# Rescheduling of the delta-rule steps over the slots of a head: decay, convolution, SiLU and output stages

A Trainium2 kernel in raw Bass, reviewed for correctness before it was run.

## The reference

~~~python
import math
import jax, jax.numpy as jnp
from jax import lax
import numpy as np
D_MODEL = 2048
BATCH = 1
SEQ = 256
DEPTH = 1
HEAD_DIM = 128
MOBA_HEADS = 8
MOBA_WIDTH = MOBA_HEADS * HEAD_DIM
MOBA_BLOCK = 256
MOBA_TOPK = 3
MOBA_Q_CHUNK = 16
DN_HEADS = 8
DN_WIDTH = DN_HEADS * HEAD_DIM
DN_CONV = 4
DN_CHUNK = 64
NORM_EPS = 1e-6
IN_SPLITS = (MOBA_WIDTH, MOBA_WIDTH, MOBA_WIDTH, MOBA_WIDTH,
             3 * DN_WIDTH, DN_WIDTH,
             DN_HEADS, DN_HEADS,
             D_MODEL, D_MODEL)
IN_WIDTH = sum(IN_SPLITS)
kernel_name = "moba_gated_deltanet_hybrid"
def rms_norm(x, gain):
    xf = x.astype(jnp.float32)
    y = xf * lax.rsqrt(jnp.mean(xf * xf, axis=-1, keepdims=True) + NORM_EPS)
    return (y * gain.astype(jnp.float32)).astype(x.dtype)
def l2_normalize(x):
    return x * lax.rsqrt(jnp.sum(x * x, axis=-1, keepdims=True) + NORM_EPS)
def alibi_slopes(n_heads):
    return jnp.exp2(-8.0 * jnp.arange(1, n_heads + 1, dtype=jnp.float32) / n_heads)
def moba_attention(q, k, v):
    b, s, nh, dh = q.shape
    q = jnp.swapaxes(q, 1, 2) * dh ** -0.5
    k = jnp.swapaxes(k, 1, 2)
    v = jnp.swapaxes(v, 1, 2)
    n_blk = -(-s // MOBA_BLOCK)
    pad = n_blk * MOBA_BLOCK - s
    k = jnp.pad(k, ((0, 0), (0, 0), (0, pad), (0, 0)))
    v = jnp.pad(v, ((0, 0), (0, 0), (0, pad), (0, 0)))
    kb = k.reshape(b, nh, n_blk, MOBA_BLOCK, dh)
    vb = v.reshape(b, nh, n_blk, MOBA_BLOCK, dh)
    slopes = alibi_slopes(nh)[None, :, None, None]
    n_top = min(MOBA_TOPK, n_blk - 1)
    n_chunk = s // MOBA_Q_CHUNK
    cq = MOBA_Q_CHUNK
    qc = q.reshape(b, nh, n_chunk, cq, dh).transpose(2, 0, 1, 3, 4)
    starts = jnp.arange(n_chunk, dtype=jnp.int32) * cq
    offs_blk = jnp.arange(MOBA_BLOCK, dtype=jnp.int32)
    bi = jnp.arange(b)[:, None, None]
    hi = jnp.arange(nh)[None, :, None]
    if n_top > 0:
        k_mean = jnp.mean(kb.astype(jnp.float32), axis=3)
        gate = jnp.einsum('bhsd,bhnd->bhsn', q.astype(jnp.float32), k_mean)
        q_blk = jnp.arange(s, dtype=jnp.int32) // MOBA_BLOCK
        past = jnp.arange(n_blk, dtype=jnp.int32)[None, :] < q_blk[:, None]
        gate = jnp.where(past, gate, -jnp.inf)
        _, top_idx = lax.top_k(gate, n_top)
        top_valid = top_idx < q_blk[:, None]
        idx_c = top_idx.reshape(b, nh, n_chunk, cq, n_top).transpose(2, 0, 1, 3, 4)
        valid_c = top_valid.reshape(b, nh, n_chunk, cq, n_top).transpose(2, 0, 1, 3, 4)
        xs = (qc, starts, idx_c, valid_c)
    else:
        xs = (qc, starts)
    def chunk_fn(args):
        qi, start = args[0], args[1]
        t = start + jnp.arange(cq, dtype=jnp.int32)
        blk = start // MOBA_BLOCK
        ko = lax.dynamic_index_in_dim(kb, blk, axis=2, keepdims=False)
        vo = lax.dynamic_index_in_dim(vb, blk, axis=2, keepdims=False)
        pos_o = blk * MOBA_BLOCK + offs_blk
        dist_o = (t[:, None] - pos_o[None, :]).astype(jnp.float32)
        lo = jnp.einsum('bhqd,bhkd->bhqk', qi, ko).astype(jnp.float32) - slopes * dist_o
        lo = jnp.where((pos_o[None, :] <= t[:, None])[None, None], lo, -jnp.inf)
        if n_top > 0:
            idx, valid = args[2], args[3]
            gidx = idx.reshape(b, nh, cq * n_top)
            kp = kb[bi, hi, gidx].reshape(b, nh, cq, n_top * MOBA_BLOCK, dh)
            vp = vb[bi, hi, gidx].reshape(b, nh, cq, n_top * MOBA_BLOCK, dh)
            pos_p = (idx[..., None] * MOBA_BLOCK + offs_blk).reshape(b, nh, cq, n_top * MOBA_BLOCK)
            dist_p = (t[None, None, :, None] - pos_p).astype(jnp.float32)
            lp = jnp.einsum('bhqd,bhqkd->bhqk', qi, kp).astype(jnp.float32) - slopes * dist_p
            lp = jnp.where(jnp.repeat(valid, MOBA_BLOCK, axis=-1), lp, -jnp.inf)
            p = jax.nn.softmax(jnp.concatenate([lp, lo], axis=-1), axis=-1).astype(vb.dtype)
            n_p = n_top * MOBA_BLOCK
            out = (jnp.einsum('bhqk,bhqkd->bhqd', p[..., :n_p], vp)
                   + jnp.einsum('bhqk,bhkd->bhqd', p[..., n_p:], vo))
        else:
            p = jax.nn.softmax(lo, axis=-1).astype(vb.dtype)
            out = jnp.einsum('bhqk,bhkd->bhqd', p, vo)
        return out
    out = lax.map(chunk_fn, xs)
    return out.transpose(1, 0, 3, 2, 4).reshape(b, s, nh * dh)
def short_conv(u, w):
    c = u.shape[-1]
    y = lax.conv_general_dilated(u, w[:, None, :].astype(u.dtype), window_strides=(1,),
                                 padding=[(DN_CONV - 1, 0)],
                                 dimension_numbers=('NWC', 'WIO', 'NWC'),
                                 feature_group_count=c)
    return jax.nn.silu(y)
def gated_delta_rule(q, k, v, g, beta):
    b, nh, s, dk = q.shape
    dv = v.shape[-1]
    c = DN_CHUNK
    n = s // c
    q = l2_normalize(q) * dk ** -0.5
    k = l2_normalize(k)
    q = q.reshape(b, nh, n, c, dk)
    k = k.reshape(b, nh, n, c, dk)
    v = v.reshape(b, nh, n, c, dv)
    g = jnp.cumsum(g.reshape(b, nh, n, c), axis=-1)
    beta = beta.reshape(b, nh, n, c)[..., None]
    kb = k * beta
    vb = v * beta
    causal = jnp.tril(jnp.ones((c, c), dtype=bool))
    strict = jnp.tril(jnp.ones((c, c), dtype=bool), -1)
    decay = jnp.exp(jnp.where(causal, g[..., :, None] - g[..., None, :], -jnp.inf))
    lower = jnp.where(strict, jnp.einsum('bhnid,bhnjd->bhnij', kb, k) * decay, 0.0)
    eye = jnp.eye(c, dtype=jnp.float32)
    tmat = lax.linalg.triangular_solve(eye + lower, jnp.broadcast_to(eye, lower.shape),
                                       left_side=True, lower=True, unit_diagonal=True)
    u = tmat @ vb
    w = tmat @ (kb * jnp.exp(g)[..., None])
    intra = jnp.where(causal, jnp.einsum('bhnid,bhnjd->bhnij', q, k) * decay, 0.0)
    def step(state, xs):
        qi, ki, ui, wi, gi, ai = xs
        v_new = ui - wi @ state
        out = (qi * jnp.exp(gi)[..., None]) @ state + ai @ v_new
        g_last = gi[..., -1:]
        state = (state * jnp.exp(g_last)[..., None]
                 + jnp.einsum('bhck,bhcv->bhkv', ki * jnp.exp(g_last - gi)[..., None], v_new))
        return state, out
    xs = tuple(jnp.moveaxis(t, 2, 0) for t in (q, k, u, w, g, intra))
    state0 = jnp.zeros((b, nh, dk, dv), jnp.float32)
    _, out = lax.scan(step, state0, xs)
    return jnp.moveaxis(out, 0, 2).reshape(b, nh, s, dv)
def hybrid_layer(x, norm_gain, w_in, conv_w, a_log, dt_bias, dn_norm_gain,
                 w_branch_a, w_branch_b, w_out):
    b, s, _ = x.shape
    f32 = jnp.float32
    h = rms_norm(x, norm_gain)
    cuts = np.cumsum(IN_SPLITS)[:-1].tolist()
    aq, ak, av, az, bqkv, bz, bbeta, balpha, gate_a, gate_b = jnp.split(h @ w_in, cuts, axis=-1)
    to_heads = lambda t: t.reshape(b, s, -1, HEAD_DIM)
    ya = moba_attention(to_heads(aq), to_heads(ak), to_heads(av)) * jax.nn.silu(az)
    bqkv = short_conv(bqkv, conv_w)
    bq, bk, bv = jnp.split(bqkv, 3, axis=-1)
    to_bhsd = lambda t: t.reshape(b, s, DN_HEADS, HEAD_DIM).transpose(0, 2, 1, 3).astype(f32)
    g = -jnp.exp(a_log.astype(f32)) * jax.nn.softplus(balpha.astype(f32) + dt_bias.astype(f32))
    beta = jax.nn.sigmoid(bbeta.astype(f32))
    o = gated_delta_rule(to_bhsd(bq), to_bhsd(bk), to_bhsd(bv),
                         jnp.swapaxes(g, 1, 2), jnp.swapaxes(beta, 1, 2))
    o = rms_norm(o.transpose(0, 2, 1, 3), dn_norm_gain).astype(x.dtype) * jax.nn.silu(to_heads(bz))
    yb = o.reshape(b, s, DN_WIDTH)
    merged = (jax.nn.sigmoid(gate_a) * (ya @ w_branch_a)
              + jax.nn.sigmoid(gate_b) * (yb @ w_branch_b))
    return x + merged @ w_out
def setup_inputs(seed: int = 0) -> dict:
    key = jax.random.key(seed)
    ks = jax.random.split(key, 12)
    f32 = jnp.float32
    nrm = lambda k, shape, scale: jax.random.normal(k, shape, f32) * scale
    x = jax.random.normal(ks[0], (BATCH, SEQ, D_MODEL), f32)
    norm_gain = 1.0 + nrm(ks[1], (DEPTH, D_MODEL), 0.02)
    w_in = nrm(ks[2], (DEPTH, D_MODEL, IN_WIDTH), D_MODEL ** -0.5)
    conv_w = nrm(ks[3], (DEPTH, DN_CONV, 3 * DN_WIDTH), DN_CONV ** -0.5)
    a_log = jnp.log(jax.random.uniform(ks[4], (DEPTH, DN_HEADS), f32, 1.0, 16.0))
    dt = jnp.exp(jax.random.uniform(ks[5], (DEPTH, DN_HEADS), f32, math.log(1e-3), math.log(1e-1)))
    dt_bias = dt + jnp.log(-jnp.expm1(-dt))
    dn_norm_gain = 1.0 + nrm(ks[6], (DEPTH, HEAD_DIM), 0.02)
    w_branch_a = nrm(ks[7], (DEPTH, MOBA_WIDTH, D_MODEL), MOBA_WIDTH ** -0.5)
    w_branch_b = nrm(ks[8], (DEPTH, DN_WIDTH, D_MODEL), DN_WIDTH ** -0.5)
    w_out = nrm(ks[9], (DEPTH, D_MODEL, D_MODEL), D_MODEL ** -0.5)
    final_norm_gain = 1.0 + nrm(ks[10], (D_MODEL,), 0.02)
    return {"x": x, "norm_gain": norm_gain, "w_in": w_in, "conv_w": conv_w,
            "a_log": a_log, "dt_bias": dt_bias, "dn_norm_gain": dn_norm_gain,
            "w_branch_a": w_branch_a, "w_branch_b": w_branch_b, "w_out": w_out,
            "final_norm_gain": final_norm_gain}
def reference(x, norm_gain, w_in, conv_w, a_log, dt_bias, dn_norm_gain,
              w_branch_a, w_branch_b, w_out, final_norm_gain):
    for layer in range(DEPTH):
        x = hybrid_layer(x, norm_gain[layer], w_in[layer], conv_w[layer], a_log[layer],
                         dt_bias[layer], dn_norm_gain[layer], w_branch_a[layer],
                         w_branch_b[layer], w_out[layer])
    return rms_norm(x, final_norm_gain)
_drawn_inputs = setup_inputs
def setup_inputs(seed=0):
    import zlib
    import numpy as np
    out = dict(_drawn_inputs(seed))
    spreads = {}
    factors = {'norm_gain': 4.98, 'dn_norm_gain': 8.0, 'final_norm_gain': 2.866}
    for name, (base, spread) in spreads.items():
        noise = np.random.default_rng([zlib.crc32(name.encode()), seed]).standard_normal(out[name].shape)
        drawn = base * np.exp(spread * noise) if base else spread * noise
        out[name] = __import__('jax').numpy.asarray(drawn.astype(out[name].dtype))
    for name, factor in factors.items():
        out[name] = (out[name] * factor).astype(out[name].dtype)
    return out
~~~

## The kernel before

This version passed the check below.

Parts that the change does not touch are left out, as marked.

~~~python
from contextlib import ExitStack
import concourse.bass as bass
from concourse import mybir
ALU = mybir.AluOpType
ACT = mybir.ActivationFunctionType
AX_X = mybir.AxisListType.X
F32 = mybir.dt.float32
F32R = mybir.dt.float32r
P = 128
SEQ, D = 256, 2048
T = SEQ // P
KT = D // P
H = 8
W = H * P
CH = 512
OFF_A = 0
OFF_B = 4 * W
OFF_BETA = 8 * W
OFF_GATE = OFF_BETA + 2 * H
NG = 2 * D // CH
NC = D // CH
RING = 4
UK = 2
UNITS = 3 * KT // UK
SLOTS = 3 * KT
LEAD = 3
BU = H // UK
OU = KT // UK
FIRST_A = H * UNITS
FIRST_B = FIRST_A + NC * BU
FIRST_O = FIRST_B + NC * BU
LEVELS = 6
EPS = 1e-6
SCALE = float(P) ** -0.5
FAR = -1e30
C_CONV, C_G, C_CUM, C_BETA, C_REST, C_SLOPE, C_ALL = 0, 12, 14, 16, 18, 19, 20
XU = KT // UK
S_TURN, S_DEC, S_KK = 18, 20, 24
S_Y = [31, 35, 39, 43, 47, 51]
S_XY = [y + 1 for y in S_Y]
S_XT = [y - 1 for y in S_Y]
S_Y0, S_R1, S_Y1, S_O, S_YT = 53, 55, 57, 59, 63
Q00, Q01, K01, K00, Q11, K11 = range(6)
D01R, D00, D01, D11, D11R = range(5)
M_TURN, M_QK, M_EXP, M_PT, M_PV, M_YT = 34, 37, 40, 42, 44, 47
def build(nc, x, norm_gain, w_in, conv_w, a_log, dt_bias, dn_norm_gain, w_a, w_b, w_out,
          final_gain, out):
    ctx = ExitStack()
    with ctx:
        def sb(name, shape, dt=F32):
            return ctx.enter_context(nc.sbuf_tensor(name, shape, dt))
        def sem(name):
            return ctx.enter_context(nc.semaphore(name))
        w_raw = sb("w_raw", [P, RING, UK * CH])
        w_hi = sb("w_hi", [P, RING, UK * CH], F32R)
        w_lo = sb("w_lo", [P, RING, UK * CH], F32R)
        xt_hi = sb("xt_hi", [P, KT, SEQ], F32R)
        xt_lo = sb("xt_lo", [P, KT, SEQ], F32R)
        ya_hi = sb("ya_hi", [P, H, SEQ], F32R)
        ya_lo = sb("ya_lo", [P, H, SEQ], F32R)
        yb_hi = sb("yb_hi", [P, H, SEQ], F32R)
        yb_lo = sb("yb_lo", [P, H, SEQ], F32R)
        wba_parts = yb_hi[:, 0:2, :].rearrange("p a n -> p (a n)").rearrange("p (k e n) -> p k e n", k=KT, e=2)
        gate = sb("gate", [P, NG, T, CH])
        x_sb = gate[:, 0:NC, :, :].rearrange("p c t n -> p (c t n)").rearrange("p (t d) -> p t d", t=T)
        last = gate[:, NC + NC // 2, :, :]
# ... lines 67 to 75 left out
        causal_flip = sb("causal_flip", [P, P])
        later = sb("later", [P, P])
        later_flip = sb("later_flip", [P, P])
        earlier = sb("earlier", [P, P])
        neg1 = sb("neg1", [P, P])
        levels = sb("levels", [P, LEVELS, P])
# ... lines 82 to 86 left out
        tabs = sb("tabs", [P, H, C_ALL])
        hs = sb("hs", [P, C_ALL])
        ba = sb("ba", [P, T, 2 * H])
        sp = sb("sp", [P, 4, T, H])
# ... lines 91 to 103 left out
        qn = sb("qn", [P, T])
        decay = sb("decay", [P, 5, P])
        vb = sb("vb", [P, T, P])
        kk = sb("kk", [P, 6, P])
# ... lines 108 to 130 left out
        pj = [ctx.enter_context(nc.psum_tensor(f"pj{i}", [P, T, CH], F32)) for i in range(2)]
        dn_ps = ctx.enter_context(nc.psum_tensor("dn_ps", [P, 2 * CH], F32))
        mo_ps = ctx.enter_context(nc.psum_tensor("mo_ps", [P, 2 * CH], F32))
        A, B = dn_ps[:, 0:CH], dn_ps[:, CH:2 * CH]
        C, E = mo_ps[:, 0:CH], mo_ps[:, CH:2 * CH]
# ... lines 136 to 274 left out
        def _(pool):
# ... lines 276 to 281 left out
            pool.memset(half[:, 2:4], 0.5).then_inc(const_step, 1)
            pool.memset(later[:, :], 0.0).then_inc(const_step, 1)
            pool.wait_ge(const_step, 5)
            pool.affine_select(out=later_flip[:, :], in_=later[:, :], compare_op=ALU.is_ge, fill=FAR, base=1 - P,
# ... lines 286 to 319 left out
            pool.wait_ge(const_step, done)
            pool.tensor_tensor(neg1[:, :], ident[:, :], own[:, 0, :], ALU.subtract).then_inc(const_step, 1)
            for n in range(LEVELS):
                wider = own[:, n + 1, :] if n + 1 < LEVELS else ones[:, :]
                pool.tensor_tensor(levels[:, n, :], wider, own[:, n, :], ALU.subtract).then_inc(const_step, 1)
            done += 1 + LEVELS
            pool.wait_ge(const_step, done)
# ... lines 327 to 343 left out
            def head(h, first):
                if not first:
                    output_norm(h - 1)
                if not first:
                    pool.wait_ge(conv_step, 12 * h)
                    pool.wait_ge(sm_ready, h)
                    pool.wait_ge(dsub_ready, 5 * h)
                    pool.wait_ge(weight_ready, h)
                row = tabs[:, bass.ds(h, 1), :]
                pool.tensor_copy(hs[:, 0:C_G], row[:, :, 0:C_G].rearrange("p a c -> p (a c)")).then_inc(taps_ready, 1)
                if first:
                    pool.wait_ge(tabs_ready, 9)
                pool.tensor_copy(hs[:, C_G:C_ALL], row[:, :, C_G:C_ALL].rearrange("p a c -> p (a c)")).then_inc(hs_ready, 1)
                pool.wait_ge(dn_z_ready, h + 1)
                pool.tensor_tensor(dn_z[:, :, :], dn_z[:, :, :],
# ... lines 359 to 371 left out
                for t, part in ((0, causal), (1, lower)):
                    pool.tensor_tensor(xf[:, t, :], v[:, :], part[:, :], ALU.mult).then_inc(xf_ready, 1)
            pool.wait_ge(rx_mean, 1)
            inv_sqrt(rx[:, 4:6], rx[:, 2:4], T).then_inc(rx_ready, 1)
# ... lines 376 to 389 left out
            for t in range(T):
                pool.wait_ge(f_mean, t + 1)
                inv_sqrt(fr[:, 2, t:t + 1], fr[:, 1, t:t + 1], 1).then_inc(fr_ready, 1)
        @block.tensor
        def _(pe):
            def keep_busy(n):
# ... lines 396 to 431 left out
            def first_unit():
# ... lines 433 to 437 left out
                for k in range(UK):
                    if k == 0:
                        pe.wait_ge(first_lo, 1)
                    else:
                        pe.wait_ge(lo_ready, 1)
                    pe.wait_ge(xt_lo_ready, k + 1)
                    for t in range(T):
                        tok = slice(t * P, (t + 1) * P)
                        cs = slice(k * CH, (k + 1) * CH)
                        pe.matmul(pj[0][:, t, :], xt_hi[:, k, tok], w_hi[:, 0, cs], start=(k == 0), stop=False)
                        pe.matmul(pj[0][:, t, :], xt_hi[:, k, tok], w_lo[:, 0, cs], start=False, stop=False)
                        mm = pe.matmul(pj[0][:, t, :], xt_lo[:, k, tok], w_hi[:, 0, cs], start=False, stop=False)
                mm.then_inc(unit_used, 1)
                turn_x(2)
                turn_x(3)
            def dn_step(s, h, first=False):
                if s == S_TURN:
                    pe.wait_ge(dn_nat_ready, T * h + T)
                    if not first:
                        pe.wait_ge(yb_lo_ready, h)
                    for p in range(3):
                        for t in range(T):
                            mm = pe.transpose(dn_ps[:, (p * T + t) * P:(p * T + t + 1) * P],
                                              dn_nat[:, t, p * P:(p + 1) * P], ident[:, :])
                    mm.then_inc(dn_turned, 1)
                if s == S_DEC:
                    pe.wait_ge(hs_ready, h + 1)
                    if not first:
                        pe.wait_ge(ya_ready, T * h)
                    for t in range(T):
                        mm = pe.matmul(E[:, t * P:(t + 1) * P], hs[:, C_G + t:C_G + t + 1].to_broadcast([P, P]),
                                       causal[:, :], start=True, stop=True)
                    mm.then_inc(dec_done, 1)
                if s == S_KK:
                    pe.wait_ge(convs_ready, 3 * (h + 1))
                    pe.matmul(A, convs[:, 3 * P:4 * P], convs[:, 0:4 * P], start=True, stop=True)
                    pe.matmul(B[:, 0:2 * P], convs[:, 2 * P:3 * P], convs[:, P:3 * P], start=True, stop=True).then_inc(kk_done, 1)
                    if not first:
                        pe.wait_ge(ya_lo_ready, h)
                    for t in range(T):
                        pe.transpose(C[:, t * P:(t + 1) * P], convs[:, (4 + t) * P:(5 + t) * P], ident[:, :])
                    pe.wait_ge(dsub_ready, 5 * (h + 1))
                    for t in range(T):
                        mm = pe.transpose(E[:, t * P:(t + 1) * P], convs[:, t * P:(t + 1) * P], ident[:, :])
                    mm.then_inc(nat_done, 1)
                if s in S_XT:
                    pe.wait_ge(v_ready, (LEVELS + 1) * h + S_XT.index(s) + 1)
                    pe.transpose(B[:, 0:P], v[:, :], ident[:, :]).then_inc(vT_done, 1)
                if s in S_Y:
                    n = S_Y.index(s)
                    pe.wait_ge(xe_ready, LEVELS * h + n + 1)
                    pe.wait_ge(mt_ready, LEVELS * h + n + 1)
                    pe.matmul(A[:, 0:P], mt[:, n, :], xe[:, :], start=True, stop=True).then_inc(y_done, 1)
                if s in S_XY:
                    n = S_XY.index(s)
                    pe.wait_ge(y_ready, LEVELS * h + n + 1)
                    pe.wait_ge(xo_ready, LEVELS * h + n + 1)
                    pe.matmul(B[:, P:2 * P], ysb[:, :], xo[:, :], start=True, stop=True).then_inc(xy_done, 1)
                if s == S_Y0:
                    pe.wait_ge(xf_ready, T * h + T)
                    pe.matmul(A[:, 0:P], xf[:, 0, :], vb[:, 0, :], start=True, stop=True).then_inc(y0_done, 1)
                if s == S_R1:
                    pe.wait_ge(y0_ready, h + 1)
                    pe.matmul(B[:, P:2 * P], kk[:, Q00, :], y[:, 0, :], start=True, stop=True)
                    pe.matmul(B[:, 0:P], kk[:, K01, :], y[:, 0, :], start=True, stop=True).then_inc(cross_done, 1)
                if s == S_Y1:
                    pe.wait_ge(r1_ready, h + 1)
                    pe.matmul(A[:, P:2 * P], xf[:, 1, :], r1[:, :], start=True, stop=True).then_inc(y1_done, 1)
                if s == S_O:
                    pe.wait_ge(y1_ready, h + 1)
                    pe.matmul(B[:, 2 * P:3 * P], kk[:, Q01, :], y[:, 0, :], start=True, stop=False)
                    pe.matmul(B[:, 2 * P:3 * P], kk[:, Q11, :], y[:, 1, :], start=False, stop=True).then_inc(o_done, 1)
                if s == S_YT:
                    pe.wait_ge(yb_ready, T * h + T)
                    for t in range(T):
                        mm = pe.transpose(A[:, t * P:(t + 1) * P], yb[:, t, :], ident[:, :])
                    mm.then_inc(ybT_done, 1)
            def mo_step(s, h, first=False):
                if s == M_TURN:
                    pe.wait_ge(mo_nat_ready, T * h + T)
                    pe.wait_ge(vb_ready, T * h + T)
                    for p in range(2):
                        for t in range(T):
                            mm = pe.transpose(C[:, (p * T + t) * P:(p * T + t + 1) * P],
                                              mo_nat[:, t, p * P:(p + 1) * P], ident[:, :])
                    mm.then_inc(mo_turned, 1)
                if s == M_QK:
                    pe.wait_ge(moT_ready, h + 1)
                    pe.wait_ge(q_squared, T * h + T)
                    pe.matmul(E[:, 0:P], moT[:, 0, 0:P], moT[:, 1, 0:P], start=True, stop=True)
                    pe.matmul(E[:, P:3 * P], moT[:, 0, P:2 * P], moT[:, 1, :], start=True, stop=True).then_inc(qk_done, 1)
                if s == M_PT:
# ... lines 530 to 568 left out
            def iteration(h, first):
                for j in range(1 if first else 0, UNITS):
                    c = j // (KT // UK)
                    k0 = (j % (KT // UK)) * UK
# ... lines 573 to 654 left out
            for t in range(T):
                pe.wait_ge(sum_ready, T * (c - 2) + t + 1)
                tok = slice(t * P, (t + 1) * P)
                for k in range(KT):
# ... lines 659 to 668 left out
                    elif k == KT - 1:
                        mm.then_inc(tile0_done, 1)
        @block.scalar
        def _(act):
            def split(slot, number, landed, first=False):
                act.wait_ge(w_landed[slot], landed - 16 if slot == 0 else landed)
                if not first:
                    act.wait_ge(unit_used, number - RING + 1)
# ... lines 677 to 703 left out
                act.wait_ge(rx_ready, 1)
                act.wait_ge(ba_turned, 1)
                for t in range(T):
                    act.activation(ba[:, t, :], C[:, t * 2 * H:(t + 1) * 2 * H], ACT.Copy,
                                   scale=rx[:, 4 + t:5 + t]).then_inc(ba_ready, 1)
                act.wait_ge(ba_ready, T)
                act.activation(ba[:, :, 0:H], ba[:, :, 0:H], ACT.Exp, scale=-1.0).then_inc(beta_exp, 1)
                act.wait_ge(tab_step, 2)
                act.activation(sp[:, 1, :, :], sp[:, 1, :, :], ACT.Exp).then_inc(tab_act, 1)
                act.wait_ge(small_landed, 48)
                act.activation(alog[:, :], alog[:, :], ACT.Exp).then_inc(tab_act, 1)
                act.wait_ge(tab_act, 2)
                act.activation(sp[:, 2, :, :], sp[:, 1, :, :], ACT.Ln, bias=ones[:, 0:1]).then_inc(tab_act, 1)
            def dn_step(s, h, first=False):
                if s == S_TURN - 2:
                    if first:
                        act.wait_ge(rx_ready, 1)
                    if not first:
                        act.wait_ge(dn_turned, h)
                        act.wait_ge(dn_z_ready, h)
                    for t in range(T):
                        wait_chunk(act, t, 3 * h, UNITS * h + UNITS // 3 - 1)
                        act.activation(dn_nat[:, t, :], pj[0][:, t, :], ACT.Copy,
                                       scale=rx[:, 4 + t:5 + t]).then_inc(dn_nat_ready, 1)
                if s == S_DEC + 1:
                    act.wait_ge(dsub_ready, 5 * (h + 1))
                    act.activation(decay[:, :, :], decay[:, :, :], ACT.Exp).then_inc(dexp_ready, 1)
                if s == S_KK - 1:
                    act.wait_ge(conv_step, 12 * h + 12)
                    if not first:
                        act.wait_ge(nat_done, h)
                    act.activation(convs[:, 0:2 * P], conv[:, 0, :], ACT.Silu).then_inc(convs_ready, 1)
                    act.activation(convs[:, 2 * P:].rearrange("p (a n) -> p a n", n=P)[:, 0:4:3, :],
                                   conv[:, 1:3, SEQ - 1:P - 1:-1], ACT.Silu).then_inc(convs_ready, 1)
                    act.activation(convs[:, 3 * P:5 * P].rearrange("p (a n) -> p a n", n=P),
                                   conv[:, 1:3, 0:P], ACT.Silu).then_inc(convs_ready, 1)
                    if not first:
                        act.wait_ge(yb_ready, T * h)
                    act.activation(dn_z[:, :, :], dn_nat[:, :, 3 * P:4 * P], ACT.Silu).then_inc(dn_z_ready, 1)
                if s == S_KK:
                    act.wait_ge(nat_done, h + 1)
                    if not first:
                        act.wait_ge(qn_ready, h)
                    for t in range(T):
                        act.activation(dn_nat[:, t, 0:P], E[:, t * P:(t + 1) * P], ACT.Square,
                                       accum_out=ssq[:, t:t + 1]).then_inc(q_squared, 1)
                if s == S_KK + 2:
                    act.wait_ge(norm_ready, h + 1)
                    if not first:
                        act.wait_ge(r1_ready, h)
                    for t in range(T):
                        act.activation(vb[:, t, :], C[:, t * P:(t + 1) * P], ACT.Copy,
                                       scale=kn[:, 3, t:t + 1]).then_inc(vb_ready, 1)
                if s in S_Y:
                    act.wait_ge(y_done, LEVELS * h + S_Y.index(s) + 1)
                    act.activation(ysb[:, :], A[:, 0:P], ACT.Copy).then_inc(y_ready, 1)
                if s == S_Y0:
                    act.wait_ge(y0_done, h + 1)
                    if not first:
                        act.wait_ge(o_done, h)
                    act.activation(y[:, 0, :], A[:, 0:P], ACT.Copy).then_inc(y0_ready, 1)
                if s == S_Y1:
                    act.wait_ge(y1_done, h + 1)
                    act.activation(y[:, 1, :], A[:, P:2 * P], ACT.Copy).then_inc(y1_ready, 1)
                if s == S_O:
                    act.wait_ge(o_done, h + 1)
                    if not first:
                        act.wait_ge(o_mean, h)
                    for t in range(T):
                        act.activation(dn_nat[:, t, P:2 * P], B[:, (1 + t) * P:(2 + t) * P], ACT.Square,
                                       accum_out=so[:, t:t + 1]).then_inc(o_squared, 1)
                if s == S_YT:
                    act.wait_ge(ybT_done, h + 1)
                    act.activation(yb_hi[:, bass.ds(h, 1), :].rearrange("p a n -> p (a n)"), A[:, 0:SEQ],
# ... lines 778 to 832 left out
            def tail_split(n):
                if n < FIRST_O + NC * OU - RING:
                    split(n % RING, n, (n // RING + 1) * 32)
                else:
                    slot = n % RING
                    act.wait_ge(w_landed[slot], (n // RING + 1) * 32 - (16 if slot == 0 else 0))
                    act.activation(parts(n)[0], w_raw[:, slot, :], ACT.Copy).then_inc(hi_ready, 1)
            for c in range(NC):
# ... lines 841 to 877 left out
        def _(dve):
            def split(slot, number, first=False):
                dve.wait_ge(hi_ready, number + 1)
                dve.tensor_tensor(w_lo[:, slot, :], w_raw[:, slot, :], w_hi[:, slot, :].bitcast(F32),
                                  ALU.subtract).then_inc(lo_ready, 1)
            dve.wait_ge(cols_turned, 1)
            dve.tensor_copy(cols[:, 0:96 + KT], E[:, 0:96 + KT]).then_inc(cols_ready, 1)
            dve.wait_ge(cols_ready, 1)
            x_banks = [A, B, C, E]
            for g in range(XU):
                dve.wait_ge(xt_hi_ready, 2 * g + 2)
                for k in (2 * g, 2 * g + 1):
                    src = x_banks[g % 4][:, (k % 2) * SEQ:(k % 2 + 1) * SEQ]
                    dve.scalar_tensor_tensor(out=xt_lo[:, k, :], in0=src, scalar=cols[:, 96 + k:97 + k],
                                             in1=xt_hi[:, k, :].bitcast(F32), op0=ALU.mult,
                                             op1=ALU.subtract).then_inc(xt_lo_ready, 1)
                    if k < UK:
                        dve.wait_ge(*((first_hi, 1) if k == 0 else (hi_ready, 1)))
                        cs = slice(k * CH, (k + 1) * CH)
                        dve.tensor_tensor(w_lo[:, 0, cs], w_raw[:, 0, cs], w_hi[:, 0, cs].bitcast(F32),
                                          ALU.subtract).then_inc(first_lo if k == 0 else lo_ready, 1)
                if g > 0:
                    split(g % RING, g)
            def start_stats():
# ... lines 902 to 906 left out
                dve.tensor_tensor(wba_parts[:, :, 1, :], wba[:, :].rearrange("p (k n) -> p k n", k=KT),
                                  wba_parts[:, :, 0, :].bitcast(F32), ALU.subtract).then_inc(wba_lo_ready, 1)
                n = 2 * H
                dve.tensor_tensor(fold[:, :], ident[0:2 * n, 0:n], ident[0:2 * n, n:2 * n], ALU.add).then_inc(wba_lo_ready, 1)
                dve.tensor_tensor_reduce(gate[:, NC + NC // 2:2 * NC, :, :].rearrange("p c t n -> p (c t n)"),
                                         x_sb[:, 1, :], x_sb[:, 1, :], 1.0, 0.0, ALU.mult,
                                         ALU.add, rx[:, 1:2]).then_inc(x_squared, 1)
                dve.wait_ge(x_squared, 1)
                dve.wait_ge(x_squared_act, 1)
                dve.tensor_scalar(rx[:, 2:4], rx[:, 0:2], 1.0 / D, EPS, ALU.mult, ALU.add).then_inc(rx_mean, 1)
            def tables():
                dve.wait_ge(ba_ready, T)
                dve.wait_ge(small_landed, 48)
                dve.tensor_tensor(sp[:, 0, :, :], ba[:, :, H:2 * H], dtb[:, None, :].to_broadcast([P, T, H]),
                                  ALU.add).then_inc(tab_step, 1)
                dve.wait_ge(tab_step, 1)
                dve.scalar_tensor_tensor(out=sp[:, 1, :, :], in0=sp[:, 0, :, :], scalar=-1.0, in1=sp[:, 0, :, :],
                                         op0=ALU.mult, op1=ALU.min).then_inc(tab_step, 1)
                dve.wait_ge(beta_exp, 1)
                dve.tensor_scalar(ba[:, :, 0:H], ba[:, :, 0:H], 1.0, None, ALU.add).then_inc(beta_ready, 1)
                dve.wait_ge(beta_ready, 1)
                dve.reciprocal(beta[:, :, :], ba[:, :, 0:H]).then_inc(beta_ready, 1)
                dve.wait_ge(tab_act, 3)
                dve.scalar_tensor_tensor(out=sp[:, 3, :, :], in0=sp[:, 0, :, :], scalar=0.0, in1=sp[:, 2, :, :],
                                         op0=ALU.max, op1=ALU.add).then_inc(tab_step, 1)
                dve.wait_ge(tab_step, 3)
                dve.scalar_tensor_tensor(out=gl[:, :, :], in0=sp[:, 3, :, :], scalar=-1.0,
                                         in1=alog[:, None, :].to_broadcast([P, T, H]), op0=ALU.mult,
                                         op1=ALU.mult).then_inc(g_ready, 1)
            def tables_cumulated():
                dve.wait_ge(cum_done, 1)
                c0 = C[:, 64:64 + T * H].rearrange("p (t h) -> p t h", t=T)
                dve.tensor_copy(cum[:, 0, :, :], c0).then_inc(cum_ready, 1)
                dve.wait_ge(cum_ready, 1)
                dve.tensor_tensor(cum[:, 1, :, :], C[:, 128:128 + T * H].rearrange("p (t h) -> p t h", t=T),
                                  cum[:, 0, :, :], ALU.subtract).then_inc(cum_ready, 1)
                dve.wait_ge(g_ready, 1)
                dve.wait_ge(cum_ready, 2)
                dve.tensor_copy(tabs[:, :, C_G:C_G + T].rearrange("p h t -> p t h"), gl[:, :, :]).then_inc(tabs_ready, 1)
                dve.tensor_copy(tabs[:, :, C_CUM], cum[:, 0, 0, :]).then_inc(tabs_ready, 1)
                dve.tensor_copy(tabs[:, :, C_CUM + 1], C[:, 192:192 + H]).then_inc(tabs_ready, 1)
                dve.tensor_copy(tabs[:, :, C_BETA], beta[:, 0, :]).then_inc(tabs_ready, 1)
                dve.tensor_copy(tabs[:, :, C_BETA + 1], C[:, 256:256 + H]).then_inc(tabs_ready, 1)
                dve.tensor_copy(tabs[:, :, C_REST], cum[:, 1, 0, :]).then_inc(tabs_ready, 1)
            def dn_step(s, h, first=False):
                if s in (S_TURN, S_DEC):
                    if s == S_TURN:
                        dve.wait_ge(dn_turned, h + 1)
                        dve.wait_ge(taps_ready, h + 1)
                        if not first:
                            dve.wait_ge(convs_ready, 3 * h)
                    for back in ((0, 1) if s == S_TURN else (2, 3)):
                        if back == 2:
                            dve.wait_ge(dec_done, h + 1)
                            if not first:
                                dve.wait_ge(kk_ready, 3 * h)
                            e1 = E[:, P:2 * P]
                            e1_flip = E[:, 2 * P - 1:P - 1:-1]
                            for block, t, e, mask in ((D00, 0, E[:, 0:P], later), (D11, 1, e1, later_flip),
                                                      (D11R, 1, e1_flip, earlier)):
                                dve.scalar_tensor_tensor(out=decay[:, block, :], in0=e,
                                                         scalar=hs[:, C_CUM + t:C_CUM + t + 1], in1=mask[:, :],
                                                         op0=ALU.subtract, op1=ALU.add).then_inc(dsub_ready, 1)
                            for block, e in ((D01, e1), (D01R, e1_flip)):
                                dve.tensor_scalar(decay[:, block, :], e, hs[:, C_REST:C_REST + 1],
                                                  0.0, ALU.add, ALU.min).then_inc(dsub_ready, 1)
                        for p in range(3):
                            tap = hs[:, C_CONV + 4 * p + 3 - back:C_CONV + 4 * p + 4 - back]
                            u_ = dn_ps[:, p * SEQ:(p + 1) * SEQ]
                            if back == 0:
                                dve.tensor_scalar(conv[:, p, :], u_, tap, None, ALU.mult).then_inc(conv_step, 1)
                            else:
                                dve.wait_ge(conv_step, 12 * h + 3 * (back - 1) + p + 1)
                                dve.scalar_tensor_tensor(out=conv[:, p, back:SEQ], in0=u_[:, 0:SEQ - back], scalar=tap,
                                                         in1=conv[:, p, back:SEQ], op0=ALU.mult,
                                                         op1=ALU.add).then_inc(conv_step, 1)
                if s == S_KK:
                    dve.wait_ge(kk_done, h + 1)
                    if not first:
                        dve.wait_ge(weight_ready, h)
                        dve.wait_ge(norm_ready, h)
                        dve.wait_ge(vb_ready, T * h)
                    for t, gram in ((0, A[:, K00 * P:(K00 + 1) * P]), (1, B[:, P:2 * P])):
                        dve.tensor_tensor_reduce(v0[:, :] if t else xe[:, :], gram, ident[:, :], 1.0, 0.0, ALU.mult, ALU.add,
                                                 ssk[:, t:t + 1]).then_inc(k_squared, 1)
                    dve.wait_ge(k_squared, T * (h + 1))
                    dve.tensor_scalar(kn[:, 0, :], ssk[:, :], EPS, None, ALU.add).then_inc(norm_eps, 1)
                    dve.wait_ge(norm_eps, h + 1)
                    dve.reciprocal(kn[:, 1, :], kn[:, 0, :]).then_inc(norm_inv, 1)
                    dve.wait_ge(norm_inv, h + 1)
                    dve.tensor_tensor(kn[:, 2, :], kn[:, 1, :], hs[:, C_BETA:C_BETA + T], ALU.mult).then_inc(weight_ready, 1)
                    dve.wait_ge(weight_ready, h + 1)
                    dve.wait_ge(dexp_ready, h + 1)
                    if not first:
                        dve.wait_ge(o_done, h)
                        dve.wait_ge(mt_ready, LEVELS * h)
                    rows = decay[:, D01R:D01 + 1, :].rearrange("p b n -> p (b n)")
                    for half, at in ((0, P), (1, 0)):
                        dve.scalar_tensor_tensor(
                            out=kk[:, 2 * half:2 * half + 2, :].rearrange("p b n -> p (b n)"),
                            in0=A[:, half * SEQ:(half + 1) * SEQ], scalar=kn[:, 2, 0:1], in1=rows[:, at:at + SEQ],
                            op0=ALU.mult, op1=ALU.mult).then_inc(kk_ready, 1)
                    dve.scalar_tensor_tensor(
                        out=kk[:, Q11:K11 + 1, :], in0=B[:, 0:2 * P].rearrange("p (a n) -> p a n", a=2),
                        scalar=kn[:, 2, 1:2], in1=decay[:, D11:D11R + 1, :],
                        op0=ALU.mult, op1=ALU.mult).then_inc(kk_ready, 1)
                if s == S_KK + 2:
                    dve.wait_ge(kk_ready, 3 * (h + 1))
                    dve.tensor_tensor(w[:, :], kk[:, K00, :], kk[:, K11, :], ALU.add).then_inc(w_ready, 1)
                    dve.wait_ge(w_ready, h + 1)
                    dve.tensor_tensor(v0[:, :], w[:, :], neg1[:, :], ALU.mult).then_inc(v0_ready, 1)
                    dve.wait_ge(v0_ready, h + 1)
                    if not first:
                        dve.wait_ge(xf_ready, T * h)
                    dve.tensor_tensor(v[:, :], v0[:, :], ident[:, :], ALU.add).then_inc(v_ready, 1)
                    dve.wait_ge(q_squared, T * (h + 1))
                    if not first:
                        dve.wait_ge(o_mean, h)
                    dve.tensor_scalar(qn[:, :], ssq[:, :], EPS, EPS * P, ALU.add, ALU.mult).then_inc(qn_ready, 1)
                if s in S_XT:
                    n = S_XT.index(s)
                    dve.wait_ge(vT_done, LEVELS * h + n + 1)
                    dve.tensor_tensor(xe[:, :], B[:, 0:P], own[:, n, :], ALU.mult).then_inc(xe_ready, 1)
                if s in S_XY:
                    dve.wait_ge(xy_done, LEVELS * h + S_XY.index(s) + 1)
                    dve.tensor_tensor(v[:, :], v[:, :], B[:, P:2 * P], ALU.subtract).then_inc(v_ready, 1)
                if s == S_R1:
                    dve.wait_ge(cross_done, h + 1)
                    if not first:
                        dve.wait_ge(y1_done, h)
                    dve.tensor_tensor(r1[:, :], vb[:, 1, :], B[:, 0:P], ALU.subtract).then_inc(r1_ready, 1)
                if s == S_O + 1:
                    dve.wait_ge(o_squared, T * (h + 1))
                    dve.wait_ge(qn_ready, h + 1)
                    if not first:
                        dve.wait_ge(ro_ready, h)
                    dve.scalar_tensor_tensor(out=ro[:, 0, :], in0=so[:, :], scalar=1.0 / P, in1=qn[:, :],
                                             op0=ALU.mult, op1=ALU.add).then_inc(o_mean, 1)
                    dve.wait_ge(dn_zg_ready, h + 1)
                    dve.wait_ge(ro_ready, h + 1)
# ... lines 1047 to 1050 left out
                if s == S_YT:
                    dve.wait_ge(yb_hi_ready, h + 1)
                    hd = bass.ds(h, 1)
                    dve.tensor_tensor(yb_lo[:, hd, :], A[:, 0:SEQ].rearrange("p (a n) -> p a n", a=1),
                                      yb_hi[:, hd, :].bitcast(F32), ALU.subtract).then_inc(yb_lo_ready, 1)
            def mo_step(s, h, first=False):
                if s == M_QK:
# ... lines 1058 to 1061 left out
                    dve.scalar_tensor_tensor(out=sm[:, :], in0=far[:, :], scalar=hs[:, C_SLOPE:C_SLOPE + 1],
                                             in1=E[:, 0:3 * P], op0=ALU.mult, op1=ALU.add).then_inc(sm_ready, 1)
                    dve.wait_ge(sm_ready, h + 1)
                    dve.tensor_reduce(mx[:, 4:5], sm[:, 0:P], AX_X, ALU.max).then_inc(max_step, 1)
# ... lines 1066 to 1080 left out
                if s == M_YT:
                    dve.wait_ge(ya_hi_ready, h + 1)
                    hd = bass.ds(h, 1)
                    dve.tensor_tensor(ya_lo[:, hd, :], C[:, 0:SEQ].rearrange("p (a n) -> p a n", a=1),
                                      ya_hi[:, hd, :].bitcast(F32), ALU.subtract).then_inc(ya_lo_ready, 1)
            def iteration(h, first):
                for s in range(SLOTS):
# ... lines 1088 to 1103 left out
            def tail_split(n):
                if n < FIRST_O + NC * OU - RING:
                    split(n % RING, n)
                else:
                    dve.wait_ge(hi_ready, n + 1)
                    hi, lo = parts(n)
                    dve.tensor_tensor(lo, w_raw[:, n % RING, :], hi.bitcast(F32), ALU.subtract).then_inc(lo_ready, 1)
            def gate_a(c):
                for t in range(T):
# ... lines 1113 to 1115 left out
            def gate_b(c):
                for t in range(T):
# ... lines 1118 to 1120 left out
                    dve.wait_ge(b_gated, T * c + t + 1)
                    dve.tensor_tensor(g, g, gate[:, c, t, :], ALU.add).then_inc(merged, 1)
            for c in range(NC):
                for j in range(BU):
# ... lines 1125 to 1129 left out
            def merged_lo(c):
                ps = [dn_ps, mo_ps][c % 2]
                for half in range(2):
                    dve.wait_ge(mT_hi_ready, 2 * c + half + 1)
                    ks = slice(4 * c + 2 * half, 4 * c + 2 * half + 2)
                    dve.tensor_tensor(xt_lo[:, ks, :].rearrange("p k t -> p (k t)"), ps[:, half * CH:(half + 1) * CH],
                                      xt_hi[:, ks, :].rearrange("p k t -> p (k t)").bitcast(F32),
                                      ALU.subtract).then_inc(mT_lo_ready, 1)
            for n in range(NC * BU):
                tail_split(FIRST_B + n + LEAD)
# ... lines 1140 to 1145 left out
            def residual(c, t):
                dve.wait_ge(x_again[c], 16)
                wait_chunk(dve, t, 3 * H + 2 * NC + c, FIRST_O + OU * c + OU - 1)
                g = gate[:, c, t, :]
                dve.tensor_tensor(g, g, pj[c % 2][:, t, :], ALU.add).then_inc(sum_ready, 1)
            fg = gate[:, NC:NC + NC // 2, :, :].rearrange("p c t n -> p (c t n)")
            for n in range(NC * OU - LEAD):
# ... lines 1153 to 1161 left out
            for t in range(T):
# ... lines 1163 to 1166 left out
                dve.wait_ge(f_squared, T * c + t + 1)
                dve.tensor_reduce(fr[:, 0, t:t + 1], fs[:, t, :], AX_X, ALU.add).then_inc(f_total, 1)
                dve.wait_ge(f_total, t + 1)
                dve.tensor_scalar(fr[:, 1, t:t + 1], fr[:, 0, t:t + 1], 1.0 / D, EPS, ALU.mult, ALU.add).then_inc(f_mean, 1)
                dve.wait_ge(fr_ready, t + 1)
                dve.wait_ge(f_gained, T * (NC - 1))
# ... lines 1173 to 1176 left out
_INS = ['x', 'norm_gain', 'w_in', 'conv_w', 'a_log', 'dt_bias', 'dn_norm_gain', 'w_branch_a', 'w_branch_b',
        'w_out', 'final_norm_gain']
def kernel(**inputs):
# ... lines 1180 to 1185 left out
    for name in _INS:
# ... lines 1187 to 1190 left out
        args.append(nc.dram_tensor(f"in_{name}_dram", a.shape, _mybir.dt.from_np(a.dtype), kind="ExternalInput").ap())
    o = nc.dram_tensor("out_dram", (SEQ, D), F32, kind="ExternalOutput").ap()
# ... lines 1193 to 1196 left out
~~~

## The change

The decay work of a head (the cumulative-gate matmul, the five differences and the Exp) is split from the last two convolution taps. It runs at slot 16 for every head but the first, which keeps slot 20 because its tables arrive late. SiLU moves one slot earlier. The closing chain from `S_Y0` to `S_YT` moves two slots later, so that its cross-engine waits have more projection matmuls to hide behind. The first closing product now needs only the first `xf` tile, and the wait for the second tile moves to the step that reads it.

~~~diff
--- before.py
+++ after.py
@@ -34,13 +34,14 @@
 SCALE = float(P) ** -0.5
 FAR = -1e30
 C_CONV, C_G, C_CUM, C_BETA, C_REST, C_SLOPE, C_ALL = 0, 12, 14, 16, 18, 19, 20
 XU = KT // UK
-S_TURN, S_DEC, S_KK = 18, 20, 24
+S_DEC, S_TURN, S_CONV, S_SILU, S_KK = 16, 18, 20, 22, 24
+S_DEC_FIRST = 20
 S_Y = [31, 35, 39, 43, 47, 51]
 S_XY = [y + 1 for y in S_Y]
 S_XT = [y - 1 for y in S_Y]
-S_Y0, S_R1, S_Y1, S_O, S_YT = 53, 55, 57, 59, 63
+S_Y0, S_R1, S_Y1, S_O, S_YT = 55, 57, 59, 61, 65
 Q00, Q01, K01, K00, Q11, K11 = range(6)
 D01R, D00, D01, D11, D11R = range(5)
 M_TURN, M_QK, M_EXP, M_PT, M_PV, M_YT = 34, 37, 40, 42, 44, 47
 def build(nc, x, norm_gain, w_in, conv_w, a_log, dt_bias, dn_norm_gain, w_a, w_b, w_out,
@@ -459,9 +460,9 @@
                         for t in range(T):
                             mm = pe.transpose(dn_ps[:, (p * T + t) * P:(p * T + t + 1) * P],
                                               dn_nat[:, t, p * P:(p + 1) * P], ident[:, :])
                     mm.then_inc(dn_turned, 1)
-                if s == S_DEC:
+                if s == (S_DEC_FIRST if first else S_DEC):
                     pe.wait_ge(hs_ready, h + 1)
                     if not first:
                         pe.wait_ge(ya_ready, T * h)
                     for t in range(T):
@@ -493,16 +494,17 @@
                     pe.wait_ge(y_ready, LEVELS * h + n + 1)
                     pe.wait_ge(xo_ready, LEVELS * h + n + 1)
                     pe.matmul(B[:, P:2 * P], ysb[:, :], xo[:, :], start=True, stop=True).then_inc(xy_done, 1)
                 if s == S_Y0:
-                    pe.wait_ge(xf_ready, T * h + T)
+                    pe.wait_ge(xf_ready, T * h + 1)
                     pe.matmul(A[:, 0:P], xf[:, 0, :], vb[:, 0, :], start=True, stop=True).then_inc(y0_done, 1)
                 if s == S_R1:
                     pe.wait_ge(y0_ready, h + 1)
                     pe.matmul(B[:, P:2 * P], kk[:, Q00, :], y[:, 0, :], start=True, stop=True)
                     pe.matmul(B[:, 0:P], kk[:, K01, :], y[:, 0, :], start=True, stop=True).then_inc(cross_done, 1)
                 if s == S_Y1:
                     pe.wait_ge(r1_ready, h + 1)
+                    pe.wait_ge(xf_ready, T * h + T)
                     pe.matmul(A[:, P:2 * P], xf[:, 1, :], r1[:, :], start=True, stop=True).then_inc(y1_done, 1)
                 if s == S_O:
                     pe.wait_ge(y1_ready, h + 1)
                     pe.matmul(B[:, 2 * P:3 * P], kk[:, Q01, :], y[:, 0, :], start=True, stop=False)
@@ -724,12 +726,12 @@
                     for t in range(T):
                         wait_chunk(act, t, 3 * h, UNITS * h + UNITS // 3 - 1)
                         act.activation(dn_nat[:, t, :], pj[0][:, t, :], ACT.Copy,
                                        scale=rx[:, 4 + t:5 + t]).then_inc(dn_nat_ready, 1)
-                if s == S_DEC + 1:
+                if s == (S_DEC_FIRST if first else S_DEC) + 1:
                     act.wait_ge(dsub_ready, 5 * (h + 1))
                     act.activation(decay[:, :, :], decay[:, :, :], ACT.Exp).then_inc(dexp_ready, 1)
-                if s == S_KK - 1:
+                if s == S_SILU:
                     act.wait_ge(conv_step, 12 * h + 12)
                     if not first:
                         act.wait_ge(nat_done, h)
                     act.activation(convs[:, 0:2 * P], conv[:, 0, :], ACT.Silu).then_inc(convs_ready, 1)
@@ -948,29 +950,29 @@
                 dve.tensor_copy(tabs[:, :, C_BETA], beta[:, 0, :]).then_inc(tabs_ready, 1)
                 dve.tensor_copy(tabs[:, :, C_BETA + 1], C[:, 256:256 + H]).then_inc(tabs_ready, 1)
                 dve.tensor_copy(tabs[:, :, C_REST], cum[:, 1, 0, :]).then_inc(tabs_ready, 1)
             def dn_step(s, h, first=False):
-                if s in (S_TURN, S_DEC):
+                if s == (S_DEC_FIRST if first else S_DEC):
+                    dve.wait_ge(dec_done, h + 1)
+                    if not first:
+                        dve.wait_ge(kk_ready, 3 * h)
+                    e1 = E[:, P:2 * P]
+                    e1_flip = E[:, 2 * P - 1:P - 1:-1]
+                    for block, t, e, mask in ((D00, 0, E[:, 0:P], later), (D11, 1, e1, later_flip),
+                                              (D11R, 1, e1_flip, earlier)):
+                        dve.scalar_tensor_tensor(out=decay[:, block, :], in0=e,
+                                                 scalar=hs[:, C_CUM + t:C_CUM + t + 1], in1=mask[:, :],
+                                                 op0=ALU.subtract, op1=ALU.add).then_inc(dsub_ready, 1)
+                    for block, e in ((D01, e1), (D01R, e1_flip)):
+                        dve.tensor_scalar(decay[:, block, :], e, hs[:, C_REST:C_REST + 1],
+                                          0.0, ALU.add, ALU.min).then_inc(dsub_ready, 1)
+                if s in (S_TURN, S_CONV):
                     if s == S_TURN:
                         dve.wait_ge(dn_turned, h + 1)
                         dve.wait_ge(taps_ready, h + 1)
                         if not first:
                             dve.wait_ge(convs_ready, 3 * h)
                     for back in ((0, 1) if s == S_TURN else (2, 3)):
-                        if back == 2:
-                            dve.wait_ge(dec_done, h + 1)
-                            if not first:
-                                dve.wait_ge(kk_ready, 3 * h)
-                            e1 = E[:, P:2 * P]
-                            e1_flip = E[:, 2 * P - 1:P - 1:-1]
-                            for block, t, e, mask in ((D00, 0, E[:, 0:P], later), (D11, 1, e1, later_flip),
-                                                      (D11R, 1, e1_flip, earlier)):
-                                dve.scalar_tensor_tensor(out=decay[:, block, :], in0=e,
-                                                         scalar=hs[:, C_CUM + t:C_CUM + t + 1], in1=mask[:, :],
-                                                         op0=ALU.subtract, op1=ALU.add).then_inc(dsub_ready, 1)
-                            for block, e in ((D01, e1), (D01R, e1_flip)):
-                                dve.tensor_scalar(decay[:, block, :], e, hs[:, C_REST:C_REST + 1],
-                                                  0.0, ALU.add, ALU.min).then_inc(dsub_ready, 1)
                         for p in range(3):
                             tap = hs[:, C_CONV + 4 * p + 3 - back:C_CONV + 4 * p + 4 - back]
                             u_ = dn_ps[:, p * SEQ:(p + 1) * SEQ]
                             if back == 0:
~~~

## The check

The check is the build for the chip, then a run in the instruction-level simulator with its race detector on. The run must end, and the outputs must be finite and agree with the reference within bounds. The ways it can end:

A. it passes
B. a data race: two accesses to the same memory (SBUF, PSUM or DRAM) that nothing orders, a PSUM bank conflict among them
C. a semaphore race: a wait that different increments can meet, or an increment or clear that is not ordered with a wait and can change what the wait sees
D. deadlock or hang: instructions wait on each other for ever, whether the build finds the cycle, the simulator stops, or the run times out
E. NaN or inf turns up in an output or on the way
F. wrong values: finite, but they differ from the reference by more than the check allows
G. a read of memory that was never written or still holds another tile's data, or an access out of bounds
H. the build refuses the kernel: no space, an operand or instruction that the hardware rules do not allow, or a check of the builder such as low-precision accumulation
I. the chip stops the program with an error

## The review, before the run

`UNITS` is 24 and `SLOTS` is 48. A step at or above 48 for head h-1 is taken to run in head h's iteration at its number minus 48; the iteration bodies are not shown. The steady order in one iteration changes as follows.
- Old: Y0 5, R1 7, Y1 9, O 11, O+1 12, YT 15, `dn_nat` copy 16, TURN 18, DEC 20.
- New: Y0 7, R1 9, Y1 11, O 13, O+1 14, `dn_nat` copy and DEC 16, Exp and YT 17, TURN 18, CONV 20, SILU 22.

The new order moves YT from before the `dn_nat` copy to after it, and moves DEC ahead of YT and TURN.

**`dn_nat` (least trust).** At `S_O`, ScalarE writes throwaway squares into `dn_nat[:, t, P:2 * P]` and signals `o_squared`. At `S_TURN - 2`, ScalarE rewrites all of `dn_nat[:, t, :]` for the next head. The waits there are `act.wait_ge(dn_turned, h)`, `act.wait_ge(dn_z_ready, h)` and `wait_chunk`, and none of them names `o_squared`.
- In the old order, ScalarE waited on `ybT_done` at slot 15. That signal follows `yb_ready`, then `o_mean`, then `o_squared`, so the squares were known to be complete.
- In the new order that wait falls at slot 17, after the copy at 16.
- `dn_turned` and `dn_z_ready` at count h belong to slots 18 and 22 of the previous iteration, so they say nothing about squares at slot 13.
- `wait_chunk` names unit 7, slots 14 and 15. TensorE has by then waited on `y1_ready`, not on anything after `o_squared`. VectorE learns of `o_squared` at slot 14, but its weight splits run three units ahead, so through them TensorE sees that only around unit 10.
- Program order on ScalarE is therefore all that separates two writes to the same bytes.

Whether the detector accepts program order alone is the question. The code suggests it does not. The two throwaway outputs in `S_KK` go to different tiles (`v0[:, :] if t else xe[:, :]`). ScalarE also waits on its own `dn_z_ready` before rewriting `dn_nat`. The Trainium skill's VectorE page likewise says the drain between operations is not a data fence, although it measures read-after-write. Values would probably still be right, since the engine is in order.

**`E` bank at slot 16.** TensorE waits `ya_ready, T * h` before writing. VectorE waits `dec_done`. The later transposes into `E` wait `dsub_ready, 5 * (h + 1)`. Safe.

**`decay`.** VectorE waits `kk_ready, 3 * h` before overwriting, Exp waits all five `dsub_ready`, and the `kk` products wait `dexp_ready`. Safe.

**`hs`.** Pool rewrites it only after `conv_step 12h`, `sm_ready h`, `dsub_ready 5h` and `weight_ready h`. TensorE waits `hs_ready, h + 1`, and VectorE inherits that through `dec_done`. Safe.

**Deadlock.** `hs_ready` now gates TensorE at slot 16. It needs `output_norm(h - 1)`, hence `o_mean` at VectorE slot 14 and `o_squared` at ScalarE slot 13, which follows `o_done` at TensorE slot 13. All are earlier, so there is no cycle.

**`xf_ready`.** Pool signals tile 0 and then tile 1, so `T * h + 1` means `xf[:, 0, :]` is done. `xf[:, 1, :]` is awaited at `S_Y1` with `T * h + T`. `v` is still rewritten only after `xf_ready, T * h`. Safe.

**`A` and `B`.** YT at 17 writes `A` after `yb_ready`. TURN at 18 waits `yb_lo_ready, h`, which also covers the reads of `B`. No bank overlap was found.

**Convolution.** The tap counts stay 12 per head and the chained waits are unchanged. SILU waits `12 * h + 12`, and CONV at 20 precedes it. The first head keeps DEC then taps at slot 20.

**Tail.** YT falls at tail slot 17. Branch A has 16 units, or 32 slots, so it ends before branch B, provided the hidden loop covers that range.

**Numerics, shapes and initialisation.** The arithmetic and operands are unchanged.

Chances: A 0.32, B 0.58, C 0.02, D 0.04, E 0.01, F 0.01, G 0.01, H 0.01, I 0.00.

Forecast: B

## The result

The version failed with a data race.

~~~text
RaceCondition: Single-core race (core 0)
WRITE(dn_nat) without proper synchronization with prior op WRITE(dn_nat) which is Activation instruction #91, but this WRITE is only synchronized with Activation instructions through #89.
Prior Instruction I-3149 : ACT Activation wait:S[o_mean]>=R[Activation_tmp_3103] out=[dt.float32@dn_nat_set+128:[[1024, 128], [1, 128]], dt.float32@so_set:[[2, 128], [1, 1]]] in=[dt.float32@dn_ps_set+640:[[1024, 128], [1, 128]], 0, 1, 0] func=ActivationFunctionType.Square  update:S[o_squared]++1
Current Instruction I-3163 : ACT Activation wait:S[tile0_done]>=R[Activation_tmp_3160] out=[dt.float32@dn_nat_set:[[1024, 128], [1, 512]]] in=[dt.float32@pj0_set:[[1024, 128], [1, 512]], 0, dt.float32@rx_set+4:[[6, 128], [1, 1]], 0] func=ActivationFunctionType.Copy  update:S[dn_nat_ready]++1
~~~

## The repair

A later version passed the same check. Against the failing version:

~~~diff
--- before.py
+++ after.py
@@ -717,18 +717,19 @@
                 act.wait_ge(tab_act, 2)
                 act.activation(sp[:, 2, :, :], sp[:, 1, :, :], ACT.Ln, bias=ones[:, 0:1]).then_inc(tab_act, 1)
             def dn_step(s, h, first=False):
                 if s == S_TURN - 2:
                     if first:
                         act.wait_ge(rx_ready, 1)
                     if not first:
                         act.wait_ge(dn_turned, h)
                         act.wait_ge(dn_z_ready, h)
+                        act.wait_ge(o_squared, T * h)
                     for t in range(T):
                         wait_chunk(act, t, 3 * h, UNITS * h + UNITS // 3 - 1)
                         act.activation(dn_nat[:, t, :], pj[0][:, t, :], ACT.Copy,
                                        scale=rx[:, 4 + t:5 + t]).then_inc(dn_nat_ready, 1)
                 if s == (S_DEC_FIRST if first else S_DEC) + 1:
                     act.wait_ge(dsub_ready, 5 * (h + 1))
                     act.activation(decay[:, :, :], decay[:, :, :], ACT.Exp).then_inc(dexp_ready, 1)
                 if s == S_SILU:
                     act.wait_ge(conv_step, 12 * h + 12)
~~~

## Why

The race is between two ScalarE writes to `dn_nat`. At `S_O`, ScalarE writes throwaway squares into `dn_nat[:, t, P:2 * P]` and signals `o_squared`. At `S_TURN - 2`, ScalarE copies the next head's projections over all of `dn_nat[:, t, :]`.

The operands in the message fit these two places.
- The prior instruction is the `Square` with t = 0. Its output starts at `dn_nat_set+128`, its accumulator is at the start of `so_set`, and its input is at `dn_ps_set+640`, which is the `B` offset 512 plus (1 + 0) * 128.
- The current instruction is the `Copy` with t = 0. It writes 512 columns from `dn_nat_set` and reads `pj0_set`.
- The two overlap in columns 128 to 255.

The change moves the closing chain two slots later. With `SLOTS` = 3 * 16 = 48, and with steps at or above 48 taken to run in the following head's iteration (that loop is in left-out lines), the orders are as follows.
- Before: `S_O` = 59 is slot 11 and `S_YT` = 63 is slot 15. The copy at `S_TURN - 2` is slot 16.
- After: `S_O` = 61 is slot 13, the copy is still slot 16, and `S_YT` = 65 is slot 17.

The old order was protected indirectly. At `S_YT`, ScalarE ran `act.wait_ge(ybT_done, h + 1)` before it reached the copy. `ybT_done` comes from transposes that wait on `yb_ready`. The normalised output in turn depends on VectorE's `o_mean`, which follows `dve.wait_ge(o_squared, T * (h + 1))`. The middle of this chain lies partly in left-out lines, but the version before passed the check.

After the change that wait comes one slot behind the copy. The copy's remaining waits are `dn_turned, h`, `dn_z_ready, h` and `wait_chunk`. The first two reach count h in the previous iteration. `wait_chunk` names projection work that does not depend on these squares. The checker therefore finds ScalarE synchronised only through its instruction #89, while the `Square` is #91. Program order on one engine did not satisfy it.

The repair is one line, `act.wait_ge(o_squared, T * h)`, placed before the copy.
- Each head adds T = 2 increments. When head h's copy is due, heads 0 to h-1 have issued exactly T * h squares, so the wait needs both squares of head h-1.
- The next increments come only after this copy in ScalarE's order, so the count cannot be met by a later event.
- The squares stand earlier in the same stream, and their own waits are met without the copy, so no deadlock arises.
- The wait names completion of the squares themselves, so it orders the two writes and does more than quiet the message. The repaired version passed.

The other parts of the change have no bearing on this message, and the repair leaves them alone. They are the `S_DEC` split with `S_DEC_FIRST`, the separate `S_CONV`, the earlier `S_SILU`, and the `xf_ready` wait split between `S_Y0` and `S_Y1`. Moving `S_O` alone would still have left `S_YT` at slot 15 in front of the copy, so the decisive edit is `S_YT` crossing slot 16 (not run).

The evidence does not settle which instruction #89 is or which head's trip raised the message. Whether the values would have been wrong is also open, because the run stopped at the race.

## On a chip

Nothing shown settles this for two writes from ScalarE to the same SBUF bytes. The Trainium skill's PSUM page calls ScalarE's queue strict FIFO, and its VectorE page measures stale same-engine reads without a semaphore (including a ScalarE accumulator output used as the next operation's scale), but neither measures write after write. If a square did land after the copy, it would corrupt columns 128 to 255 of `dn_nat`, which the `S_TURN` transposes read.

## The review in hindsight

The review forecast B and named the pair of writes that the tool reported. The deciding step was to convert the step numbers to slots and ask which waits ScalarE had passed before the copy: "In the new order that wait falls at slot 17, after the copy at 16." It then checked each remaining wait (`dn_turned`, `dn_z_ready`, `wait_chunk`) and showed that none carries `o_squared`.

The open point, "Whether the detector accepts program order alone is the question", was argued from the separate throwaway tiles in `dve.tensor_tensor_reduce(v0[:, :] if t else xe[:, :], ...)`, from ScalarE's wait on its own `dn_z_ready` and from the skill's VectorE page. The separate tiles avoid the same kind of hazard, two writes of one engine to the same bytes, and the run confirmed the reading. Its remark that the values would probably be right remains unconfirmed.

## What to carry to other kernels

When steps are moved in a hand-scheduled pipeline, list for each buffer the waits that its next writer has already passed on its own engine, including waits that belong to other steps. A wait moved past that writer can remove protection that no line names. Treat throwaway outputs as real writes: this race detector refused two ScalarE writes to the same bytes that only program order separated, and a wait on the first writer's own completion count ordered them here.
